# A change to a kernel

A Trainium2 kernel in Tile. Each change is traced through the code before it is run; then its result is given, and at the end why.

## The inputs

From the reference program:

~~~python
D_MODEL = 1024
BATCH = 1
SEQ = 1024
DEPTH = 1
DEC_BATCH = 8
DEC_SEQ = 16
PAST_LEN = 1024
CHUNK = 64
Q_BLOCK = 128
M_EXPAND = 2
D_INNER = M_EXPAND * D_MODEL
M_HEADDIM = 64
M_HEADS = D_INNER // M_HEADDIM
M_GROUPS = 8
M_HPG = M_HEADS // M_GROUPS
D_STATE = 128
CONV_K = 4
CONV_DIM = D_INNER + 2 * M_GROUPS * D_STATE
SSD_CHUNK = CHUNK
A_HEADS = 16
A_HEADDIM = 64
D_ATTN = A_HEADS * A_HEADDIM
IN_SIZES = (D_INNER, CONV_DIM, M_HEADS, D_ATTN, D_ATTN, D_ATTN, A_HEADS, D_ATTN, D_MODEL, D_MODEL)
D_IN = D_INNER + CONV_DIM + M_HEADS + 4 * D_ATTN + A_HEADS + 2 * D_MODEL
DN_ALPHA = (2 * DEPTH) ** 0.25
DN_BETA = (8 * DEPTH) ** -0.25
LN_EPS = 1e-5
RMS_EPS = 1e-5
kernel_name = 'hybrid_ssd_fox_stream_step'
~~~

The reference program's inputs, by name, type and shape:

~~~text
x_prompt: float32 [1, 1024, 1024]
x_sample: float32 [8, 16, 1024]
cache_k: float32 [1, 8, 1024, 16, 64]
cache_v: float32 [1, 8, 1024, 16, 64]
cache_logf: float32 [1, 8, 1024, 16]
state_ssm: float32 [1, 8, 32, 64, 128]
state_conv: float32 [1, 8, 3, 4096]
w_in: float32 [1, 1024, 12336]
conv_w: float32 [1, 4, 4096]
conv_b: float32 [1, 4096]
dt_bias: float32 [1, 32]
a_log: float32 [1, 32]
d_skip: float32 [1, 32]
mnorm_w: float32 [1, 2048]
b_f: float32 [1, 16]
b_merge: float32 [1, 2048]
w_br_m: float32 [1, 2048, 1024]
w_br_a: float32 [1, 1024, 1024]
w_out: float32 [1, 1024, 1024]
ln_g: float32 [1, 1024]
ln_b: float32 [1, 1024]
~~~

## The kernel

This version passes the check below. Parts that the changes do not touch are left out, as marked.

~~~python
from contextlib import ExitStack
import numpy as np
import concourse.bacc as bacc
import concourse.bass as bass
import concourse.tile as tile
from concourse import mybir
from concourse._compat import with_exitstack
from concourse.bass_utils import run_bass_kernel_spmd
F32 = mybir.dt.float32
F32R = mybir.dt.float32r
BF16 = mybir.dt.bfloat16
AF = mybir.ActivationFunctionType
ALU = mybir.AluOpType
PSUM = bass.MemoryType.PSUM
DRAM = bass.MemoryType.DRAM
P = 128
D = 1024
KT = 8
SEQ = 1024
NB = 8
NS = 8
T = SEQ + P
CW = 384
# ... lines 24 to 35 left out
def in_tiles():
    order = []
    for g in range(8):
        at = {"z0": Z0 + 256 * g, "z1": Z0 + 256 * g + 128, "x0": XS0 + 256 * g, "x1": XS0 + 256 * g + 128,
              "b": B0 + 128 * g, "c": C0 + 128 * g}
        order += [(at[n], 0.5 if n[0] == "z" else None) for n in GROUP_ORDER]
    gates = [(MM0 + 128 * j, 0.5) for j in range(8)] + [(MA0 + 128 * j, 0.5) for j in range(8)]
    order += gates[:GATES_SSD]
    for hp in range(8):
# ... lines 45 to 48 left out
CONST_COLS = {}
def constants():
    i = np.arange(P)
    st, t = i // 16, i % 16
    same = st[:, None] == st[None, :]
    parts = {
        "tri": i[:, None] <= i[None, :],
        "bd": same & (i[:, None] <= i[None, :]),
        "smask": st[:, None] == np.arange(8)[None, :],
# ... lines 58 to 61 left out
        "bdgt": same & (i[:, None] > i[None, :]),
    }
    out = []
    for group in (parts, late):
        at = 0
        for n, a in group.items():
            CONST_COLS[n] = (at, a.shape[1])
            at += a.shape[1]
        out.append(np.ascontiguousarray(np.concatenate(list(group.values()), 1).astype(np.float32)))
    return out
def masks():
# ... lines 73 to 81 stand in the diff
        self.gen, self.wait, self.later = None, 0.0, []
    def start(self, gen):
        self.drain()
        self.gen, self.wait = gen, 1.0
    def step(self):
        try:
            self.wait += next(self.gen)
        except StopIteration:
            self.gen = None
    def tick(self):
        for item in self.later[:]:
# ... lines 93 to 99 left out
    def after(self, ticks, fn):
        self.later.append([ticks, fn])
    def drain(self):
        while self.gen is not None:
            self.step()
        while self.later:
            self.later.pop(0)[1]()
@with_exitstack
def trunk_step(ctx: ExitStack, tc: tile.TileContext, I, O):
    nc = tc.nc
    ve, ac, po, te, sy = nc.vector, nc.scalar, nc.gpsimd, nc.tensor, nc.sync
    dr = ctx.enter_context(tc.tile_pool(name="dr", bufs=1, space=DRAM))
    ps = ctx.enter_context(tc.tile_pool(name="ps", bufs=1, space=PSUM))
    cp = ctx.enter_context(tc.tile_pool(name="cp", bufs=1))
    wp = ctx.enter_context(tc.tile_pool(name="wp", bufs=2))
    flow = Flow()
    def pt(tag, name):
        return ps.tile([P, 512], F32, tag=tag, name=name, bufs=2)
    banks = ["d"]
    def bank(name):
        banks.append(banks.pop(0))
        return pt(banks[-1], name)
    def ch(c):
        return slice(c * CW, (c + 1) * CW)
    ym_d = dr.tile([16, P, T], F32, name="ym_d")
# ... lines 125 to 140 stand in the diff
    epst = cp.tile([P, 1], F32, name="epst")
    todo = [(I["wdtf"], None, KT * 48)]
    todo += [(I["wt"][i], scale, 1024) for i, (_, scale) in enumerate(in_tiles())]
    todo += [(I["wbr"][i], None, 1024) for i in range(24)]
    todo += [(I["w_out"][k], 0.5, 1024) for k in range(2)]
    raws, ready, count = [], [], [0]
    def fetch():
        if todo:
            src, scale, cols = todo.pop(0)
            i = count[0]
            count[0] += 1
            raw = wp.tile([P, 1024], F32, tag="wr", name=f"wr{i}")
            with tc.high_priority(6000 if i > 1 else 0):
                sy.dma_start(raw[:, :cols], src)
            raws.append((i, raw, scale, cols))
    def split(more=True):
        if not raws:
            return
        i, raw, scale, cols = raws.pop(0)
        hi = wp.tile([P, 1024], F32R, tag="wh", name=f"wh{i}")
        lo = wp.tile([P, 1024], F32R, tag="wl", name=f"wl{i}")
        with tc.high_priority(6000):
            if scale is None:
                ac.copy(hi[:, :cols], raw[:, :cols])
                po.tensor_tensor(lo[:, :cols], raw[:, :cols], hi[:, :cols].bitcast(F32), ALU.subtract)
            else:
                ac.mul(hi[:, :cols], raw[:, :cols], scale)
                ve.scalar_tensor_tensor(lo[:, :cols], raw[:, :cols], scale, hi[:, :cols].bitcast(F32),
                                        ALU.mult, ALU.subtract)
        ready.append((hi, lo))
        if more:
            fetch()
    def next_w():
        w = ready.pop(0)
        split()
        return w
    def passes(out, n, wcol, rhs):
        for k in range(n):
            wh, wl = wcol(k)
            xh, xl = rhs(k)
            te.matmul(out, wh, xh, start=(k == 0), stop=False)
            te.matmul(out, wh, xl, start=False, stop=False)
            te.matmul(out, wl, xh, start=False, stop=(k == n - 1))
# ... lines 184 to 186 left out
    def x_slots(name):
        return [(xp.tile([P, KT, CW], F32R, tag=f"xhi{c}", name=f"{name}h{c}"),
                 xp.tile([P, KT, CW], F32R, tag=f"xlo{c}", name=f"{name}l{c}")) for c in range(NCH)]
    def dense(rhs, evac, m=P):
        hi, lo = next_w()
        for c in range(NCH):
            d = bank(f"d{count[0]}_{c}")[:m, :CW]
# ... lines 194 to 196 left out
    X = x_slots("x")
    ssd_stack = ExitStack()
    s1 = ssd_stack.enter_context(tc.tile_pool(name="s1", bufs=1))
# ... lines 200 to 205 left out
    ones = s1.tile([P, 32], F32, name="ones")
# ... lines 207 to 209 left out
    cst = s1.tile([P, ncol], F32, name="cst")
    ceo = s1.tile([P, 2, 4, 2, 16], F32, name="ceo")
    def C(n):
        at, w = CONST_COLS[n]
        return cst[:, at:at + w]
    spa = ssd_stack.enter_context(tc.tile_pool(name="spa", bufs=1))
    lazy = {}
    pro_stack = ExitStack()
    pp = pro_stack.enter_context(tc.tile_pool(name="pp", bufs=1))
    dbf = pp.tile([48, 1], F32, name="dbf")
# ... lines 220 to 232 stand in the diff
    def CP(n):
        at, w = CONST_COLS[n]
        return cpro[:, at:at + w]
    fetch()
    split(more=False)
    ve.memset(sgn[0:32, :], 1.0)
    ve.memset(sgn[32:48, :], -1.0)
    for c in range(NCH):
        for h in range(4):
            k = slice(2 * h, 2 * h + 2)
            xr = pp.tile([P, 2, CW], F32, tag="xr", name=f"xr{c}_{h}", bufs=4)
            sy.dma_start(xr[:], I["xT"][c][:, k, :])
            ac.copy(X[c][0][:, k, :], xr[:])
            ve.tensor_tensor(X[c][1][:, k, :], xr[:], X[c][0][:, k, :].bitcast(F32), ALU.subtract)
        if c == 0:
            sy.dma_start(dbf[:], I["dtfb"])
    fetch()
    sy.dma_start(ident[:], I["ident"])
    sy.dma_start(cst[:], I["const"])
    sy.dma_start(cpro[:], I["const2"])
    sy.dma_start(alog[:], I["a_log"].to_broadcast([P, 32]))
    sy.dma_start(dsk[:], I["d_skip"].to_broadcast([P, 32]))
    sy.dma_start(mcol[:], I["mnorm"])
# ... lines 256 to 262 stand in the diff
    dense(X, evac_dtf, m=48)
    def tables():
        po.memset(ones[:], 1.0)
        po.memset(fones[:], 1.0)
# ... lines 267 to 274 stand in the diff
        ve.tensor_scalar(cw[:], cw[:], 0.5, None, ALU.mult)
        ve.tensor_scalar(cb[:], cb[:], 0.5, None, ALU.mult)
        ac.activation(alog[:], alog[:], AF.Exp)
        yield 1
        tp = pt("t", "dtft")
        for b in range(9):
            te.transpose(tp[:, b * 48:(b + 1) * 48], dtf[:, b * P:(b + 1) * P], ident[0:48, 0:48])
        W9 = 9 * 48
        u, e, s, s2, pl = (pp.tile([P, W9], F32, name=n) for n in ("u", "e", "s", "s2", "pl"))
        ve.tensor_copy(u[:], tp[:, :W9])
        ac.activation(e[:], u[:], AF.Abs)
        ac.activation(e[:], e[:], AF.Exp, scale=-1.0)
        ve.tensor_scalar(s[:], e[:], 2.0, None, ALU.add)
        ve.reciprocal(s[:], s[:])
        ve.tensor_tensor(s[:], s[:], e[:], ALU.mult)
        ve.tensor_tensor(s2[:], s[:], s[:], ALU.mult)
        ve.tensor_scalar(pl[:], s2[:], 1.0 / 17, 1.0 / 15, ALU.mult, ALU.add)
        for n in (13, 11, 9, 7, 5, 3, 1):
            ve.tensor_tensor(pl[:], pl[:], s2[:], ALU.mult)
            ve.tensor_scalar(pl[:], pl[:], 1.0 / n, None, ALU.add)
        ve.tensor_tensor(pl[:], pl[:], s[:], ALU.mult)
        ve.tensor_scalar(u[:], u[:], 0.0, None, ALU.max)
        ve.scalar_tensor_tensor(u[:], pl[:], 2.0, u[:], ALU.mult, ALU.add)
        uv = u[:].rearrange("p (b c) -> p b c", c=48)
        ve.tensor_copy(dtm[:], uv[:, :, 0:32])
        ve.scalar_tensor_tensor(catm[:, :, 0:32], dtm[:], -1.0,
                                alog[:, None, :].to_broadcast([P, 9, 32]), ALU.mult, ALU.mult)
        ve.tensor_scalar(catm[:, :, 32:48], uv[:, :, 32:48], -1.0, None, ALU.mult)
        sy.dma_start(O["logf"], catm[:, :, 32:48])
        yield 8
        ve.memset(sfx[:, SEQ:SEQ + 1], 0.0)
        for q in range(1, -1, -1):
            d = pt("u", f"sfx{q}")
            for j in range(4):
                te.matmul(d[:, j * P:(j + 1) * P], clf[:, 4 * q + j, :], CP("trige"), start=True, stop=True)
            for j in range(3, -1, -1):
                b = 4 * q + j
                ve.tensor_scalar(sfx[:, b * P:(b + 1) * P], d[:, j * P:(j + 1) * P],
                                 sfx[:, (b + 1) * P:(b + 1) * P + 1], None, ALU.add)
            yield 4
        po.tensor_scalar(nsf[:], sfx[:, 1:SEQ + 1], -1.0, None, ALU.mult)
        sy.dma_start(cs_d[:, 0:SEQ], nsf[:])
        yield 20
        cf = catm[:].rearrange("p b c -> p (b c)")
        q1 = pt("y", "q1")
        te.matmul(q1[:, :384], C("tri"), cf[:, :384], start=True, stop=True)
# ... lines 321 to 326 stand in the diff
        te.matmul(q2[:, :384], CP("trigt"), cf[:, :384], start=True, stop=True)
        te.matmul(q2[:, 384:432], CP("bdgt"), cf[:, 384:432], start=True, stop=True)
        q2v = q2[:, :432].rearrange("p (b c) -> p b c", c=48)
        ac.activation(wdt[:], q2v[:, :, 0:32], AF.Exp)
        ma = pp.tile([P, 8, 32], F32, name="ma")
        ve.tensor_tensor(ma[:], catm[:, 8:9, 0:32].to_broadcast([P, 8, 32]),
                         C("smask")[:, :, None].to_broadcast([P, 8, 32]), ALU.mult)
        yield 2
# ... lines 335 to 340 stand in the diff
        te.matmul(q4[:, :256], fones[:], ma[:].rearrange("p b h -> p (b h)"), start=True, stop=True)
        ac.activation(eas[:], q4[:, :256].rearrange("p (b h) -> p b h", h=32), AF.Exp)
        yield 2
        for c in range(NCH):
            d = pt("t", f"fm{c}")
            for j in range(3):
                b = 3 * c + j
                te.matmul(d[:48, j * P:(j + 1) * P], catm[:, b, :], C("tri") if b < 8 else C("bd"),
# ... lines 349 to 366 stand in the diff
            raw = spa.tile([P, PAD + 256 + 8 * SW], F32, tag="raw", name=f"raw{name}_{c}", bufs=5)
            acc = spa.tile([P, CW], F32, tag="acc", name=f"acc{name}_{c}", bufs=16)
            n = CW if c < 2 else 256
            w3, bias = cw[:, ct, 3:4], cb[:, ct:ct + 1]
            if c == 0:
                po.memset(raw[:, 0:PAD], 0.0)
            else:
                po.tensor_copy(raw[:, 0:PAD], raws_[-1][:, CW:CW + PAD])
            ac.copy(raw[:, PAD:PAD + n], d[:, :n])
            ac.activation(acc[:], d, AF.Identity, bias=bias, scale=w3)
            parts = [(acc[:, :n], lambda j: raw[:, j:j + n])]
            if c == 2:
                sv = raw[:, PAD + 256:].rearrange("p (b w) -> p b w", w=SW)
                po.tensor_copy(sv[:, :, 0:3], sconv.rearrange("p (b w) -> p b w", w=3))
                ac.copy(sv[:, :, 3:], d[:, 256:].rearrange("p (b w) -> p b w", w=16))
                parts.append((acc[:, 256:].rearrange("p (b w) -> p b w", w=16), lambda j: sv[:, :, j:j + 16]))
                po.tensor_copy(nconv[:, 0:3], raw[:, 256:259])
                po.tensor_copy(nconv[:, 3:].rearrange("p (b w) -> p b w", w=3), sv[:, :, 16:])
            for a, src in parts:
                for j in range(3):
                    ve.scalar_tensor_tensor(a, src(j), cw[:, ct, j:j + 1], a, ALU.mult, ALU.add)
            ac.activation(raw[:, :CW], acc[:], AF.Tanh)
            ve.scalar_tensor_tensor(acc[:], raw[:, :CW], 1.0, acc[:], ALU.add, ALU.mult)
            raws_.append(raw)
            out.append(acc)
        dense(X, evac)
        return out
    def silu_dense(pool, tag, name, bufs, whole=None):
        out = []
        def evac(c, d):
            if whole is None:
                z = pool.tile([P, CW], F32, tag=tag, name=f"{name}_{c}", bufs=bufs)[:]
# ... lines 399 to 401 left out
            ve.scalar_tensor_tensor(z, z, 1.0, d, ALU.add, ALU.mult)
            out.append(z)
        dense(X, evac)
        return out
    def group_dense(g):
# ... lines 407 to 409 left out
        ct = dict(x0=(2 * g, 0), x1=(2 * g + 1, 1), b=(16 + g, 2), c=(24 + g, 3))
        r = {}
        for n in GROUP_ORDER:
            if n[0] == "z":
                r[n] = silu_dense(spa, "z", f"z{g}{n}", 9)
            else:
                i, at = ct[n]
                r[n] = conv_dense(i, f"{g}{n}", sconv[:, at, :], nconv[:, at, :])
        sy.dma_start(O["conv"][g], nconv[:])
        return r
    def group(g, r):
# ... lines 421 to 424 left out
        hs = slice(4 * g, 4 * g + 4)
        Y = 2.25
        st = {"S": None}
        xdt, wx, bt, Sb, mm, ces, yps, cbms = {}, {}, {}, {}, {}, {}, {}, {}
        sqs = sp.tile([P, 3, CW], F32, tag="sqs", name=f"sqs{g}", bufs=1)
        def transp(b):
            c, js = b // 3, slice(b % 3 * P, (b % 3 + 1) * P)
            tp = pt("t", f"tp{g}_{b}")
            for i in range(2):
                te.transpose(tp[:, i * P:(i + 1) * P], xs[i][c][:, js], ident[:])
            te.transpose(tp[:, 256:384], Bf[c][:, js], ident[:])
# ... lines 436 to 444 left out
            parts = sp.tile([P, 768], F32R, tag="parts", name=f"parts{g}", bufs=1)
# ... lines 446 to 452 left out
        def stack():
            stk = sp.tile([112, 4, 384], F32R, tag="stk", name=f"stk{g}", bufs=1)
            src = up_d[g].rearrange("(q i t) c -> i t q c", q=4, i=2)
# ... lines 456 to 461 left out
        def cbt(c):
            cbp = pt("t", f"cb{g}_{c}")
            for j in range(3):
                js = slice(j * P, (j + 1) * P)
# ... lines 466 to 473 left out
        def states(c):
            blks = range(3 * c, min(3 * c + 3, 8))
            dS = []
            for j, b in enumerate(blks):
                if j % 2 == 0:
                    d = pt("u", f"dS{g}_{b}")
                at = slice(256 * (j % 2), 256 * (j % 2) + 256)
# ... lines 481 to 484 left out
                Sn = sp.tile([P, 4, 64], F32, tag="S", name=f"S{g}_{b}", bufs=4)
# ... lines 486 to 491 left out
        def rows(c, i):
# ... lines 493 to 512 left out
        def readout(c, i):
            yp = pt("y", f"y{g}_{c}_{i}")
            for j in range(3):
                b, js = 3 * c + j, slice(j * P, (j + 1) * P)
# ... lines 517 to 552 left out
        def sample_decay(q):
            sv = s0[:].rearrange("p b (h d) -> p b h d", h=4)
            for bb in range(2 * q, 2 * q + 2):
                po.tensor_tensor(sv[:, bb], sv[:, bb],
                                 eas[:, bb, hs][:, :, None].to_broadcast([P, 4, 64]), ALU.mult)
        def sample_state(h, stk):
            sv = s0[:].rearrange("p (h q i) c -> p h i q c", h=2, i=2)
            for i in range(2):
                up = pt("u", f"up{g}_{h}_{i}")
                rows_ = slice(64 * i, 64 * i + 48)
                for q in range(2):
                    te.matmul(up[:, 256 * q:256 * q + 256], stk[rows_, 2 * h + q, 0:128],
                              stk[rows_, 2 * h + q, 128:384], start=True, stop=True)
                part = sv[:, h, i]
                ve.tensor_tensor(part, part, up[:].rearrange("p (q c) -> p q c", q=2), ALU.add)
        rows(0, 0)
        rows(0, 1)
        for c in range(NCH):
            for j in range(3):
                transp(3 * c + j)
                yield Y
                if c and j == 0:
                    for i in range(2):
                        readout(c - 1, i)
                        rows(c, i)
                        yield Y
            cbt(c)
            yield Y
            if c == 2:
                stk = stack()
                sample_out()
                yield Y
            decay(c, 0)
            yield Y
# ... lines 587 to 590 left out
            yield Y
            decay(c, 1)
            yield Y
        readout(2, 0)
        yield Y
        readout(2, 1)
        yield Y
        for h in range(2):
            sample_state(h, stk)
            yield Y
        sy.dma_start(O["ssm_s"][g], s0[:])
        sy.dma_start(O["ssm_p"][g], st["S"][:])
        pss = pt("u", f"ss{g}")
        for c in range(NCH):
            te.matmul(pss[32 * c:32 * c + 32, :CW], ones[:], sqs[:, c, :], start=True, stop=True)
        srow = sp.tile([P, CW], F32, tag="yt", name=f"srow{g}", bufs=2)
        ac.copy(srow[:96, :], pss[:96, :CW])
        for c in range(NCH):
            sy.dma_start(ss_d[g:g + 1, ch(c)], srow[32 * c:32 * c + 1, :])
    def gate_dense(j, pool, tag, bufs):
        def evac(c, d):
            t = pool.tile([P, CW], F32, tag=tag, name=f"gate{j}_{c}", bufs=bufs)
            ac.activation(t[:], d, AF.Tanh, bias=bcol[:, j:j + 1])
            sy.dma_start(gate_d[j][:, ch(c)], t[:])
        dense(X, evac)
    def halves(c):
        n = CW if c < 2 else 256
        return slice(0, n), slice(c * CW, c * CW + n)
    def pair_dense(hp):
        fp = lazy["fp"]
# ... lines 621 to 627 stand in the diff
                tp = pt("y", f"vt{hp}_{c}")
                for j in range(3):
                    te.transpose(tp[:, j * P:(j + 1) * P], vf[:, j * P:(j + 1) * P], ident[:])
                ac.copy(vt[:, 3 * c:3 * c + 3, :], tp[:, :CW].rearrange("p (b d) -> p b d", b=3))
            flow.after(2, turn)
        dense(X, evac_v)
        gs = r["gs"] = fp.tile([P, T], F32, tag="gs", name=f"gs{hp}", bufs=2)
        silu_dense(fp, None, None, None, whole=gs)
        qst = r["qst"] = [fp.tile([P, SEQ], F32R, tag=f"qst{e}", name=f"qst{hp}_{e}", bufs=1) for e in range(2)]
        qbd = r["qbd"] = fp.tile([P, 8, 2, 16], F32, tag="qbd", name=f"qbd{hp}", bufs=2)
        po.memset(qbd[:], 0.0)
        def evac_q(c, d):
            a, b = halves(c)
            for e in range(2):
                hr = slice(64 * e, 64 * e + 64)
                lr = slice(64 - 64 * e, 128 - 64 * e)
                ac.copy(qst[e][hr, b], d[hr, a])
                ve.tensor_tensor(qst[e][lr, b], d[hr, a], qst[e][hr, b].bitcast(F32), ALU.subtract)
                if c == 2:
                    ve.tensor_copy(qbd[hr, :, e, :], d[hr, 256:].rearrange("p (b w) -> p b w", w=16))
        dense(X, evac_q)
        kh = r["kh"] = [fp.tile([P, SEQ], F32R, tag=f"kh{e}", name=f"kh{hp}_{e}", bufs=1) for e in range(2)]
        kl = r["kl"] = [fp.tile([P, SEQ], F32R, tag=f"kl{e}", name=f"kl{hp}_{e}", bufs=1) for e in range(2)]
# ... lines 651 to 657 stand in the diff
                po.tensor_copy(knew[:], kf[:, 256:])
            for e in range(2):
                hr = slice(64 * e, 64 * e + 64)
                lr = slice(64 - 64 * e, 128 - 64 * e)
                ac.copy(kh[e][hr, b], d[hr, a])
                ve.tensor_tensor(kl[e][hr, b], d[hr, a], kh[e][hr, b].bitcast(F32), ALU.subtract)
                sy.dma_start(kh[e][lr, b].bitcast(F32), kh[e][hr, b].bitcast(F32))
                sy.dma_start(kl[e][lr, b].bitcast(F32), kl[e][hr, b].bitcast(F32))
        dense(X, evac_k)
# ... lines 667 to 722 stand in the diff
                for j in range(m):
                    te.transpose(tp[:, j * P:(j + 1) * P], prob[:, (b0 + j) * P:(b0 + j + 1) * P], ident[:])
                src = tp[:, :m * P].rearrange("p (b d) -> p b d", b=m)
                if (i + turn) % 2:
                    ac.copy(PT[:, b0:b0 + m, :], src)
# ... lines 728 to 766 stand in the diff
            if i == 2:
                te.matmul(sps[:, :P], ident_bf[:], mask_bf[:, half, :], start=True, stop=False)
            kc = kvs.pop(0) if i < 2 else None
            for j in range(4):
                ql = qbd[:, 4 * half + j].rearrange("p e q -> p (e q)")
# ... lines 772 to 782 stand in the diff
                s["o"] = pt("u", f"so{hp}_{half}")
            vc = kvs.pop(0)
            for kb in range(4 * part, (4, 9)[part]):
                for j in range(4):
                    rhs = vc[:, j, (kb % 4) * P:(kb % 4) * P + P] if kb < 8 else vt[:, 8, :]
# ... lines 788 to 794 stand in the diff
            te.transpose(tp[:, :P], st[half]["os"][:], ident[:])
            tv = tp[:, :P].rearrange("p (b e q) -> p b e q", b=4, e=2)
            gv = gs[:, SEQ + 64 * half:SEQ + 64 * half + 64].rearrange("p (b q) -> p b q", b=4)
# ... lines 798 to 848 stand in the diff
    pro_stack.close()
    lazy["spb"] = ssd_stack.enter_context(tc.tile_pool(name="spb", bufs=1))
    for g in range(1, 8):
        flow.start(group(g - 1, r))
        r = group_dense(g)
    flow.start(group(7, r))
    for j in range(GATES_SSD):
        gate_dense(j, spa, "z", 9)
    flow.drain()
# ... lines 858 to 870 stand in the diff
    mg = ExitStack()
    accp = mg.enter_context(tc.tile_pool(name="accp", bufs=1))
    acc = accp.tile([P, 8, T], F32, name="acc")
    m2 = ExitStack()
    mp = m2.enter_context(tc.tile_pool(name="mp", bufs=1))
    ssr = mp.tile([P, 72], F32, name="ssr")
    sy.dma_start(ssr[:], ss_d[:].rearrange("g t -> (g t)").rearrange("(p j) -> p j", p=P))
    ac.activation(ssr[:], ssr[:], AF.Sqrt, bias=epst[:], scale=1.0 / 256)
    ve.reciprocal(ssr[:], ssr[:])
    sy.dma_start(rs_d[:].rearrange("g t -> (g t)").rearrange("(p j) -> p j", p=P), ssr[:])
    rb = {}
    def load_rows(src_y, kts, slots, norm):
        for i, kt in enumerate(kts):
            y = mp.tile([P, T], F32, tag="yr", name=f"yr{norm}{kt}", bufs=2)
            sy.dma_start(y[:], src_y[kt])
            if norm:
                g = kt // 2
                if kt % 2 == 0 or not rb:
                    rb[0] = mp.tile([P, T], F32, tag="rsb", name=f"rsb{kt}", bufs=1)
                    sy.dma_start(rb[0][:], rs_d[g:g + 1, :].to_broadcast([P, T]))
                ve.scalar_tensor_tensor(y[:], y[:], mcol[:, kt:kt + 1], rb[0][:], ALU.mult, ALU.mult)
            for c in range(NCH):
                h, l = slots[c][0][:, i, :], slots[c][1][:, i, :]
                ac.copy(h, y[:, ch(c)])
                ve.tensor_tensor(l, y[:, ch(c)], h.bitcast(F32), ALU.subtract)
            yield 3
    def a_slots(name):
        return [(mp.tile([P, 4, CW], F32R, tag=f"ahi{c}", name=f"{name}h{c}"),
                 mp.tile([P, 4, CW], F32R, tag=f"alo{c}", name=f"{name}l{c}")) for c in range(NCH)]
    def quarter(slots, evac):
        for u in range(4):
            wh, wl = next_w()
            for jj in range(2):
                for c in range(NCH):
                    d = bank(f"dq{count[0]}_{jj}_{c}")[:, :CW]
                    at = jj * 512
                    passes(d, 4, lambda k: (wh[:, at + k * P:at + k * P + P], wl[:, at + k * P:at + k * P + P]),
# ... lines 908 to 914 left out
    for j in range(GATES_SSD + GATES_FOX, 16):
        gate_dense(j, mp, "gt", 4)
# ... lines 917 to 919 left out
    quarter(A0, lambda j, c, d: ac.copy(acc[:, j, ch(c)], d))
# ... lines 921 to 923 left out
    whole(B0s, lambda j, c, d: ve.tensor_tensor(acc[:, j, ch(c)], acc[:, j, ch(c)], d, ALU.add))
    flow.drain()
    gt = {}
    def gate_in(j, c):
        t = mp.tile([P, CW], F32, tag="gt", name=f"g{j}_{c}", bufs=4)
        sy.dma_start(t[:], gate_d[j][:, ch(c)])
        return t
    def evac_m(j, c, d):
        a = acc[:, j, ch(c)]
        t = gate_in(j, c)
        ve.tensor_tensor(a, a, d, ALU.add)
        ve.scalar_tensor_tensor(a, t[:], 1.0, a, ALU.add, ALU.mult)
# ... lines 936 to 954 left out
        raw = wp.tile([P, 1024], F32, tag="wr", name=f"wor{k}")
# ... lines 956 to 964 left out
    for c in range(NCH):
# ... lines 966 to 972 left out
        for j in range(3):
            b = 3 * c + j
            js = slice(j * P, (j + 1) * P)
            r = op.tile([P, D], F32, tag="r", name=f"r{b}", bufs=3)
            w = 512 if b < 8 else 256
            st = op.tile([P, 4, 6], F32, tag="st", name=f"st{b}", bufs=2)
# ... lines 979 to 997 left out
def host_inputs(a):
    f = {k: np.asarray(v) for k, v in a.items()}
    c = np.ascontiguousarray
    I = {}
# ... lines 1002 to 1005 left out
    def cols(m, at, n=P):
# ... lines 1007 to 1012 left out
    def half(m):
# ... lines 1014 to 1039 left out
def host_outputs(r):
# ... lines 1041 to 1045 left out
    kp, ks = heads(r["k"])
# ... lines 1047 to 1059 left out
    I = {n: nc.dram_tensor(f"in_{n}", a.shape, mybir.dt.from_np(a.dtype), kind="ExternalInput").ap()
         for n, a in arrays.items()}
# ... lines 1062 to 1066 left out
~~~

## The check

Each version is built for the chip and then run in the instruction-level simulator with its race detector on. The run must end, and the outputs must be finite and agree with the reference within bounds. A version can fail by a data race, a semaphore race, a deadlock, NaN or inf, wrong values, a read of memory that it has not written, or a refusal by the build. The simulator fills memory that was never written with NaN and refuses most reads of bytes that still belong to an earlier tile. Tile gives a tile its slot at its first write; tiles of one tag take their slots in the order in which the code first writes them, while other ready work may be reordered; a deadlock over slots is found when the kernel is built.

## Change 1, to the kernel above

~~~diff
--- before.py
+++ after.py
@@ -73,9 +73,10 @@
     i = np.arange(P)
     st, t = i // 16, i % 16
     b4, q = i // 32, i % 16
-    out = [i[None, :] > i[:, None]]
+    out = []
     for half in range(2):
         out.append(~((st[None, :] == (4 * half + b4)[:, None]) & (t[None, :] <= q[:, None])))
+    out += [np.ones((P, P), bool), i[:, None] > i[None, :], np.zeros((P, P), bool)]
     return np.ascontiguousarray(np.stack([np.where(m, BIG, 0.0) for m in out], 1).astype(np.float32))
 class Flow:
     def __init__(self):
@@ -125,16 +126,15 @@
     ya_d = dr.tile([8, P, T], F32, name="ya_d")
     ss_d = dr.tile([8, T], F32, name="ss_d")
     rs_d = dr.tile([8, T], F32, name="rs_d")
-    cp_d = dr.tile([16, SEQ], F32, name="cp_d")
+    mn_d = dr.tile([8, 4, 2, 256], F32, name="mn_d")
     cs_d = dr.tile([P, SEQ + P], F32, name="cs_d")
     up_d = dr.tile([8, P, 768], F32, name="up_d")
     ac_d = dr.tile([32, T], F32, name="ac_d")
-    rc_d = dr.tile([8, 16, P], F32, name="rc_d")
+    rc_d = dr.tile([8, 4, 2, 256], F32, name="rc_d")
     gate_d = dr.tile([16, P, T], F32, name="gate_d")
     ident = cp.tile([P, P], F32, name="ident")
     ident_bf = cp.tile([P, P], BF16, name="ident_bf")
-    mask_bf = cp.tile([P, 2, P], BF16, name="mask_bf")
-    pmask = cp.tile([P, P], F32, name="pmask")
+    ckt = cp.tile([P, 8, 16], F32, name="ckt")
     dcol = cp.tile([P, 16], F32, name="dcol")
     mcol = cp.tile([P, 16], F32, name="mcol")
     bcol = cp.tile([P, 16], F32, name="bcol")
@@ -220,13 +220,13 @@
     sgn = pp.tile([48, 1], F32, name="sgn")
     alog = pp.tile([P, 32], F32, name="alog")
     dsk = pp.tile([P, 32], F32, name="dsk")
-    mk = pp.tile([P, 3, P], F32, name="mk")
     clf = pp.tile([P, 8, P], F32, name="clf")
     sfx = pp.tile([P, SEQ + 1], F32, name="sfx")
     nsf = pp.tile([P, SEQ], F32, name="nsf")
     catm = pp.tile([P, 9, 48], F32, name="catm")
     dtf = pp.tile([48, T], F32, name="dtf")
-    ff = pp.tile([16, T], F32, name="ff")
+    ff = pp.tile([16, P], F32, name="ff")
+    pre = pp.tile([P, 8, 16], F32, name="pre")
     acf = pp.tile([32, T], F32, name="acf")
     cpro = pp.tile([P, I["const2"].shape[1]], F32, name="cpro")
     fones = pp.tile([P, P], F32, name="fones")
@@ -256,7 +256,6 @@
     sy.dma_start(bcol[:], I["b_merge"])
     sy.dma_start(cw[:], I["conv_w"])
     sy.dma_start(cb[:], I["conv_b"])
-    sy.dma_start(mk[:], I["masks"])
     sy.dma_start(clf[:], I["cache_logf"])
     def evac_dtf(c, d):
         ve.tensor_scalar(dtf[:, ch(c)], d, dbf[:, 0:1], sgn[:, 0:1], ALU.add, ALU.mult)
@@ -267,8 +266,6 @@
         po.memset(ceo[:], 0.0)
         po.memset(epst[:], EPS)
         ac.copy(ident_bf[:], ident[:])
-        ac.copy(mask_bf[:], mk[:, 1:3, :])
-        ac.copy(pmask[:], mk[:, 0, :])
         ve.tensor_copy(dcol[0:64, :], dsk[0:64, :].rearrange("p (c e) -> p c e", e=2)[:, :, 0])
         ve.tensor_copy(dcol[64:128, :], dsk[64:128, :].rearrange("p (c e) -> p c e", e=2)[:, :, 1])
         ve.tensor_scalar(bcol[:], bcol[:], 0.5, None, ALU.mult)
@@ -321,6 +318,7 @@
         te.matmul(q1[:, 384:432], C("bd"), cf[:, 384:432], start=True, stop=True)
         q1v = q1[:, :432].rearrange("p (b c) -> p b c", c=48)
         ve.tensor_scalar(nacum[:], q1v[:, :, 0:32], -1.0, None, ALU.mult)
+        ve.tensor_copy(ckt[:], q1v[:, 0:8, 32:48])
         ac.activation(xac[:], q1v[:, 8, 0:32], AF.Exp)
         yield 2
         q2 = pt("y", "q2")
@@ -335,6 +333,10 @@
         q3 = pt("y", "q3")
         te.matmul(q3[:, :384], fones[:], cf[:, :384], start=True, stop=True)
         q3v = q3[:, :384].rearrange("p (b c) -> p b c", c=48)
+        ve.memset(pre[:, 0, :], 0.0)
+        for b in range(1, 8):
+            ve.tensor_tensor(pre[:, b, :], pre[:, b - 1, :], q3v[:, b - 1, 32:48], ALU.add)
+        ve.tensor_tensor(ckt[:], ckt[:], pre[:], ALU.add)
         ac.activation(ea[:], q3v[:, :, 0:32], AF.Exp)
         yield 2
         q4 = pt("y", "q4")
@@ -349,18 +351,12 @@
                           start=True, stop=True)
             ac.copy(acf[:, ch(c)], d[0:32, :CW])
             sy.dma_start(ac_d[:, ch(c)], acf[:, ch(c)])
-            for j in range(3):
-                b = 3 * c + j
-                bs = slice(b * P, (b + 1) * P)
-                if 0 < b < 8:
-                    ve.tensor_scalar(ff[:, bs], d[32:48, j * P:(j + 1) * P], ff[:, b * P - 1:b * P], None, ALU.add)
-                else:
-                    ve.tensor_copy(ff[:, bs], d[32:48, j * P:(j + 1) * P])
+            if c == 2:
+                ve.tensor_copy(ff[:], d[32:48, 256:384])
             yield 3
-        sy.dma_start(cp_d[:], ff[:, :SEQ])
         csv = cs_d[:].rearrange("(hp b e) k -> hp b e k", b=8, e=2)
         for b in range(8):
-            sy.dma_start(csv[:, b, :, SEQ:], ff[:, SEQ:])
+            sy.dma_start(csv[:, b, :, SEQ:], ff[:])
     def conv_dense(ct, name, sconv, nconv):
         out, raws_ = [], []
         def evac(c, d):
@@ -621,7 +617,7 @@
         r = {}
         vt = r["vt"] = fp.tile([P, 9, P], F32, tag="vt", name=f"vt{hp}", bufs=2)
         def evac_v(c, d):
-            vf = fp.tile([P, CW], F32, tag="kv1", name=f"vf{hp}_{c}", bufs=4)
+            vf = fp.tile([P, CW], F32, tag="kv1", name=f"vf{hp}_{c}", bufs=3)
             ac.copy(vf[:], d)
             sy.dma_start(O["v"][hp][:, ch(c)], vf[:])
             def turn():
@@ -651,7 +647,7 @@
         knew = r["knew"] = fp.tile([P, P], F32, tag="knew", name=f"knew{hp}", bufs=2)
         def evac_k(c, d):
             a, b = halves(c)
-            kf = fp.tile([P, CW], F32, tag="kv1", name=f"kf{hp}_{c}", bufs=4)
+            kf = fp.tile([P, CW], F32, tag="kv1", name=f"kf{hp}_{c}", bufs=3)
             ac.copy(kf[:], d)
             sy.dma_start(O["k"][hp][:, ch(c)], kf[:])
             if c == 2:
@@ -667,56 +663,106 @@
         return r
     def pair(hp, r):
         fp = lazy["fp"]
+        X_ = mybir.AxisListType.X
         vt, gs, qst, qbd, kh, kl, knew = (r[n] for n in ("vt", "gs", "qst", "qbd", "kh", "kl", "knew"))
-        cbias = []
-        for e in range(2):
-            t = fp.tile([P, SEQ], F32, tag="cbias", name=f"cbias{hp}_{e}", bufs=2)
-            h = 2 * hp + e
-            sy.dma_start(t[:], cp_d[h:h + 1, :].to_broadcast([P, SEQ]))
-            cbias.append(t)
-        rsum = fp.tile([P, 8, 2], F32, tag="rsum", name=f"rsum{hp}", bufs=2)
+        rsum = fp.tile([P, 4, 16], F32, tag="rsum", name=f"rsum{hp}", bufs=1)
         def kv(src, name):
             t = fp.tile([P, 4, 512], F32, tag="kv", name=name, bufs=2)
             sy.dma_start(t[:], src)
             return t
         kvs = [kv(I["cache_k"][hp, 0, i], f"kc{hp}_0_{i}") for i in range(2)]
-        def reduce_to(prob, ks, sps, bias, mn, i):
-            ve.tensor_tensor_reduce(prob[:, ks], sps, bias, scale=1.0, scalar=3.0e38, op0=ALU.add, op1=ALU.min,
-                                    accum_out=mn[:, i:i + 1])
-        def softmax(prob, n, mn, k, sums):
-            at = 0
-            if k > 1:
-                ve.tensor_reduce(mn[:, 3:4], mn[:, 0:k], mybir.AxisListType.X, ALU.min)
-                at = 3
-            ac.activation(prob[:, :n], prob[:, :n], AF.Exp, bias=mn[:, at:at + 1], scale=-1.0, accum_out=sums)
-        def new_rows(name):
-            return (fp.tile([P, T], F32, tag="prob", name=f"p{name}", bufs=3),
-                    fp.tile([P, 4], F32, tag="mn", name=f"mn{name}", bufs=6))
-        def scores(qb, e):
-            prob, mn = new_rows(f"{hp}_{qb}_{e}")
-            n = (qb + 1) * P
-            ql = qst[e][:, qb * P:(qb + 1) * P]
-            last = fp.tile([P, P], F32, tag="last", name=f"last{hp}_{qb}_{e}", bufs=2)
-            po.tensor_tensor(last[:], cbias[e][:, n - P:n], pmask[:], ALU.add)
-            pieces = 0
-            for k0 in range(0, n, 512):
-                wr = min(512, n - k0)
-                w = max(256, wr)
-                sps = pt("t", f"s{hp}_{qb}_{e}_{k0}")
-                te.matmul(sps[:, :w], ql, kh[e][:, k0:k0 + w], start=True, stop=False)
-                te.matmul(sps[:, :w], ql, kl[e][:, k0:k0 + w], start=False, stop=True)
-                full = min(wr, n - P - k0)
-                if full:
-                    ks = slice(k0, k0 + full)
-                    reduce_to(prob, ks, sps[:, :full], cbias[e][:, ks], mn, pieces)
-                    pieces += 1
-                if k0 + wr == n:
-                    reduce_to(prob, slice(n - P, n), sps[:, wr - P:wr], last[:], mn, pieces)
-                    pieces += 1
-            softmax(prob, n, mn, pieces, rsum[:, qb, e:e + 1])
-            return prob
+        S, minr, mb = {}, {}, {}
+        def rows_of(j):
+            tag, n = ("st8", 8) if j == 3 else ("st6", 6)
+            if j == 0:
+                for e in range(2):
+                    S[0, e] = S[1, e][:, 4:6, :]
+                return
+            for e in range(2):
+                t = fp.tile([P, n, 256], F32, tag=tag, name=f"st{hp}_{j}_{e}", bufs=2)
+                S[j, e] = t[:, 0:2 * j + 2, :] if j > 1 else t
+        def scores(j, i):
+            if i == 0:
+                rows_of(j)
+            qs = slice(256 * j, 256 * j + 256)
+            for e in range(2):
+                h = 2 * hp + e
+                sps = pt("t", f"s{hp}_{j}_{e}_{i}")
+                for x in range(2):
+                    ks = slice((2 * i + x) * P, (2 * i + x + 1) * P)
+                    o = sps[:, 256 * x:256 * x + 256]
+                    te.matmul(o, kh[e][:, ks], qst[e][:, qs], start=True, stop=False)
+                    te.matmul(o, kl[e][:, ks], qst[e][:, qs], start=False, stop=True)
+                for x in range(2):
+                    kb = 2 * i + x
+                    o, col = sps[:, 256 * x:256 * x + 256], ckt[:, kb, h:h + 1]
+                    if i == j:
+                        at = 2 + 1 - x
+                        ve.scalar_tensor_tensor(S[j, e][:, kb, :], o, col,
+                                                mask_bf[:, at:at + 2, :].rearrange("p a q -> p (a q)"),
+                                                ALU.add, ALU.add)
+                    else:
+                        ac.activation(S[j, e][:, kb, :], o, AF.Identity, bias=col)
+            if i == 0:
+                S[j, "f"] = fp.tile([P, 2, 256], F32, tag="fold", name=f"fm{hp}_{j}", bufs=1)
+            for e in range(2):
+                f = S[j, "f"][:, e, :]
+                for kb in (2 * i, 2 * i + 1)[i == 0:]:
+                    ve.tensor_tensor(f, S[j, e][:, 0, :] if kb == 1 else f, S[j, e][:, kb, :], ALU.min)
+        def turn(f, out, op, name):
+            t = fp.tile([P, 256], F32, tag="turn", name=f"t{name}", bufs=1)
+            ve.transpose(t[:], f)
+            ve.tensor_reduce(out, t[:].rearrange("p (b k) -> p b k", k=32), X_, op)
+        def across(src, m, op, name):
+            tp = pt("y", f"ac{name}{hp}")
+            te.transpose(tp[:m, :P], src, ident[:])
+            row = fp.tile([64, 32], F32, tag="row", name=f"row{name}{hp}", bufs=2)
+            ve.tensor_reduce(row[:m, :], tp[:m, :P].rearrange("p (g q) -> p q g", g=4), X_, op)
+            return row
+        def mins(j, at, unit):
+            if unit not in minr:
+                minr[unit] = fp.tile([P, 2, 16], F32, tag="minr", name=f"minr{hp}_{unit}", bufs=2)
+            for e in range(2):
+                turn(S[j, "f"][:, e, :], minr[unit][:, at, 8 * e:8 * e + 8], ALU.min, f"m{hp}_{j}_{e}")
+        def share(unit, js):
+            n, j0 = len(js), js[0]
+            row = across(minr[unit][:, 0:n, :].rearrange("p j b -> p (j b)"), 16 * n, ALU.min, f"m{unit}_")
+            sy.dma_start(mn_d[hp, j0:j0 + n].rearrange("j e (b q) -> (j e b) q", q=32), row[:16 * n, :])
+            t = fp.tile([P, 2 if unit == "a" else 1, 2, 256], F32, tag="mb" if unit == "b" else "mb2",
+                        name=f"mb{hp}_{unit}", bufs=1)
+            sy.dma_start(t[:, 0:n], mn_d[hp, j0:j0 + n].rearrange("j e q -> (j e q)")[None].to_broadcast([P, 512 * n]))
+            for i, j in enumerate(js):
+                mb[j] = t[:, i]
+        def weights(j, part, parts):
+            n = 2 * j + 2
+            k0, k1 = n * part // parts, n * (part + 1) // parts
+            for e in range(2):
+                w = S[j, e][:, k0:k1, :]
+                eng = ve if j < 2 else po
+                eng.tensor_tensor(w, w, mb[j][:, e, None, :].to_broadcast([P, k1 - k0, 256]), ALU.subtract)
+                ac.activation(w, w, AF.Exp, scale=-1.0)
+        def values(j, part=0, parts=1):
+            n = 2 * j + 2
+            if part == 0:
+                S[j, "o"] = pt("u", f"o{hp}_{j}")
+            o = S[j, "o"]
+            for kb in range(n * part // parts, n * (part + 1) // parts):
+                q0 = P if kb == n - 1 else 0
+                for e in range(2):
+                    te.matmul(o[64 * e:64 * e + 64, q0:256], vt[:, kb, 64 * e:64 * e + 64], S[j, e][:, kb, q0:256],
+                              start=(kb == 0), stop=(kb == n - 1))
+            if part == parts - 1:
+                qs = slice(256 * j, 256 * j + 256)
+                ve.tensor_tensor(gs[:, qs], gs[:, qs], o[:, :256], ALU.mult)
+        def sums(j):
+            n = 2 * j + 2
+            for e in range(2):
+                f = fp.tile([P, 256], F32, tag="sfold", name=f"fs{hp}_{j}_{e}", bufs=1)
+                for kb in range(1, n):
+                    po.tensor_tensor(f[:], S[j, e][:, 0, :] if kb == 1 else f[:], S[j, e][:, kb, :], ALU.add)
+                turn(f[:], rsum[:, j, 8 * e:8 * e + 8], ALU.add, f"s{hp}_{j}_{e}")
         def turned(prob, nb, name, turn):
-            PT = fp.tile([P, 9, P], F32, tag="PT", name=f"PT{name}", bufs=3)
+            PT = fp.tile([P, 9, P], F32, tag="st6", name=f"PT{name}", bufs=2)
             for i, b0 in enumerate(range(0, nb, 4)):
                 m = min(4, nb - b0)
                 tp = pt("y", f"tp{name}_{b0}")
@@ -728,39 +774,27 @@
                 else:
                     ve.tensor_copy(PT[:, b0:b0 + m, :], src)
             return PT
-        def values(qb, PTs):
-            o = pt("u", f"o{hp}_{qb}")
-            for kb in range(qb + 1):
-                for e in range(2):
-                    te.matmul(o[64 * e:64 * e + 64, :P], vt[:, kb, 64 * e:64 * e + 64], PTs[e][:, kb, :],
-                              start=(kb == 0), stop=(kb == qb))
-            qs = slice(qb * P, (qb + 1) * P)
-            ve.tensor_tensor(gs[:, qs], gs[:, qs], o[:, :P], ALU.mult)
-        rows = [(qb, e) for qb in range(8) for e in range(2)]
-        probs, PTs = {}, {}
-        for i in range(len(rows) + 4):
-            if i < len(rows):
-                probs[i] = scores(*rows[i])
-                yield YF
-            if 0 <= i - 2 < len(rows):
-                qb, e = rows[i - 2]
-                PTs[i - 2] = turned(probs.pop(i - 2), qb + 1, f"{hp}_{qb}_{e}", e)
-                yield YF
-            if i >= 4 and i % 2 == 1 and i - 5 < len(rows):
-                values(rows[i - 5][0], (PTs.pop(i - 5), PTs.pop(i - 4)))
-                yield YF
-        ve.reciprocal(rsum[:], rsum[:])
-        yield YF
+        def reduce_to(prob, ks, sps, bias, mn, i):
+            ve.tensor_tensor_reduce(prob[:, ks], sps, bias, scale=1.0, scalar=3.0e38, op0=ALU.add, op1=ALU.min,
+                                    accum_out=mn[:, i:i + 1])
+        def softmax(prob, mn, sums):
+            ve.tensor_reduce(mn[:, 3:4], mn[:, 0:3], X_, ALU.min)
+            ac.activation(prob[:], prob[:], AF.Exp, bias=mn[:, 3:4], scale=-1.0, accum_out=sums)
         st = {}
-        def s_bias(half):
+        biases = {}
+        def s_bias(half, i):
+            if (half, i) in biases or half > 1:
+                return
             r0 = hp * 16 + half * 8
-            t = fp.tile([P, T], F32, tag="sbias", name=f"sb{hp}_{half}", bufs=1)
-            sy.dma_start(t[:], cs_d[r0:r0 + 8, None, :].to_broadcast([8, 16, T]))
-            return t
+            w = 512 if i < 2 else P
+            t = biases[half, i] = fp.tile([P, w], F32, tag="sbias", name=f"sb{hp}_{half}_{i}", bufs=2)
+            sy.dma_start(t[:], cs_d[r0:r0 + 8, None, 512 * i:512 * i + w].to_broadcast([8, 16, w]))
         def s_scores(half, i):
             if i == 0:
-                prob, mn = new_rows(f"s{hp}_{half}")
-                st[half] = dict(prob=prob, mn=mn, bias=s_bias(half))
+                prob = fp.tile([P, T], F32, tag="st8", name=f"ps{hp}_{half}", bufs=2)
+                mn = fp.tile([P, 4], F32, tag="mn", name=f"mns{hp}_{half}", bufs=4)
+                st[half] = dict(prob=prob, mn=mn)
+            s_bias(half, i)
             s = st[half]
             w = 512 if i < 2 else P
             sps = pt("t", f"ss{hp}_{half}_{i}")
@@ -772,11 +806,15 @@
                 te.matmul(sps[32 * j:32 * j + 32, :w], ql, kc[:, j, :] if i < 2 else knew[:],
                           start=(i < 2), stop=True)
             ks = slice(512 * i, 512 * i + w)
-            reduce_to(s["prob"], ks, sps[:, :w], s["bias"][:, ks], s["mn"], i)
+            reduce_to(s["prob"], ks, sps[:, :w], biases[half, i][:], s["mn"], i)
             if i == 2:
                 s["sums"] = fp.tile([P, 1], F32, tag="ssum", name=f"ssum{hp}_{half}", bufs=2)
-                softmax(s["prob"], T, s["mn"], 3, s["sums"][:])
+                softmax(s["prob"], s["mn"], s["sums"][:])
                 ve.reciprocal(s["sums"][:], s["sums"][:])
+            if i == 0:
+                s_bias(half, 1)
+            elif half == 0 or i == 1:
+                s_bias(half + (i == 2), (i + 1) % 3)
         def s_values(half, part):
             s = st[half]
             if part == 0:
@@ -788,7 +826,7 @@
                     te.matmul(s["o"][32 * j:32 * j + 32, :P], s["PT"][:, kb, 32 * j:32 * j + 32], rhs,
                               start=(kb == 0), stop=(kb == 8))
             if part == 1:
-                s["os"] = fp.tile([P, P], F32, tag="os", name=f"os{hp}_{half}", bufs=2)
+                s["os"] = fp.tile([P, P], F32, tag="os", name=f"os{hp}_{half}", bufs=1)
                 ve.tensor_scalar(s["os"][:], s["o"][:, :P], s["sums"][:, 0:1], None, ALU.mult)
         def s_out(half):
             tp = pt("y", f"sot{hp}_{half}")
@@ -798,51 +836,72 @@
             for e in range(2):
                 hr = slice(64 * e, 64 * e + 64)
                 ve.tensor_tensor(gv[hr], gv[hr], tv[hr, :, e, :], ALU.mult)
-        s_scores(0, 0)
-        kvs.append(kv(I["cache_k"][hp, 1, 0], f"kc{hp}_1_0"))
-        yield YS
-        s_scores(0, 1)
-        kvs.append(kv(I["cache_k"][hp, 1, 1], f"kc{hp}_1_1"))
-        yield YS
-        s_scores(0, 2)
-        rt = pt("y", f"rt{hp}")
-        te.transpose(rt[:16, :P], rsum[:].rearrange("p b e -> p (b e)"), ident[:])
-        rts = fp.tile([16, P], F32, tag="rts", name=f"rts{hp}", bufs=2)
-        ac.copy(rts[:], rt[:16, :P])
-        sy.dma_start(rc_d[hp], rts[:])
-        yield YS
-        s_scores(1, 0)
-        kvs.append(kv(I["cache_v"][hp, 0, 0], f"vc{hp}_0_0"))
-        yield YS
-        st[0]["PT"] = turned(st[0]["prob"], 9, f"s{hp}_0", 0)
-        yield YS
-        s_scores(1, 1)
-        kvs.append(kv(I["cache_v"][hp, 0, 1], f"vc{hp}_0_1"))
-        yield YS
-        s_scores(1, 2)
-        rb = fp.tile([P, 8, P], F32, tag="sbias", name=f"rb{hp}", bufs=1)
-        for e in range(2):
-            sy.dma_start(rb[64 * e:64 * e + 64, :, :],
-                         rc_d[hp].rearrange("(b e) q -> e b q", e=2)[e][None].to_broadcast([64, 8, P]))
-        yield YS
-        s_values(0, 0)
-        kvs.append(kv(I["cache_v"][hp, 1, 0], f"vc{hp}_1_0"))
-        yield YS
-        st[1]["PT"] = turned(st[1]["prob"], 9, f"s{hp}_1", 1)
-        yield YS
-        s_values(0, 1)
-        kvs.append(kv(I["cache_v"][hp, 1, 1], f"vc{hp}_1_1"))
-        yield YS
-        po.tensor_tensor(gs[:, :SEQ], gs[:, :SEQ], rb[:].rearrange("p b q -> p (b q)"), ALU.mult)
-        s_out(0)
-        yield YS
-        s_values(1, 0)
-        yield YS
-        s_values(1, 1)
-        yield YS
-        s_out(1)
+        def more_k(half, i):
+            kvs.append(kv(I["cache_k"][hp, half, i], f"kc{hp}_{half}_{i}"))
+        def more_v(half, i):
+            kvs.append(kv(I["cache_v"][hp, half, i], f"vc{hp}_{half}_{i}"))
+        def turn_s(half):
+            st[half]["PT"] = turned(st[half]["prob"], 9, f"s{hp}_{half}", half)
+        def norms():
+            row = across(rsum[:].rearrange("p j b -> p (j b)"), 64, ALU.add, "s")
+            ve.reciprocal(row[:], row[:])
+            sy.dma_start(rc_d[hp].rearrange("j e (b q) -> (j e b) q", q=32), row[:])
+            for i in range(2):
+                rb = S["rb", i] = fp.tile([P, 2, 256], F32, tag="sbias", name=f"rb{hp}_{i}", bufs=2)
+                for e in range(2):
+                    sy.dma_start(rb[64 * e:64 * e + 64],
+                                 rc_d[hp][2 * i:2 * i + 2, e, :][None].to_broadcast([64, 2, 256]))
+        def normed():
+            for i in range(2):
+                qs = slice(512 * i, 512 * i + 512)
+                po.tensor_tensor(gs[:, qs], gs[:, qs], S["rb", i][:].rearrange("p j q -> p (j q)"), ALU.mult)
+        s_bias(0, 0)
+        plan = [
+            (0.0, (scores, 3, 0)),
+            (1.3, (scores, 3, 1)),
+            (2.6, (scores, 3, 2)),
+            (3.9, (scores, 3, 3), (mins, 3, 0, "b")),
+            (5.2, (scores, 1, 0)),
+            (6.5, (scores, 1, 1), (mins, 1, 1, "a")),
+            (7.2, (share, "b", (3,))),
+            (7.8, (scores, 0, 0), (mins, 0, 0, "a")),
+            (10.5, (weights, 3, 0, 4)),
+            (11.5, (share, "a", (0, 1))),
+            (12.0, (weights, 3, 1, 4)),
+            (13.5, (weights, 3, 2, 4), (values, 3, 0, 4)),
+            (15.0, (weights, 3, 3, 4), (values, 3, 1, 4)),
+            (15.6, (weights, 1, 0, 1), (weights, 0, 0, 1)),
+            (16.5, (values, 3, 2, 4)),
+            (18.0, (values, 3, 3, 4)),
+            (18.5, (values, 1)),
+            (19.2, (values, 0), (sums, 3)),
+            (19.9, (scores, 2, 0)),
+            (21.1, (scores, 2, 1)),
+            (22.3, (scores, 2, 2), (mins, 2, 0, "c")),
+            (23.5, (s_scores, 0, 0), (more_k, 1, 0), (sums, 1), (sums, 0)),
+            (24.8, (s_scores, 0, 1), (more_k, 1, 1)),
+            (26.0, (share, "c", (2,))),
+            (27.0, (s_scores, 0, 2)),
+            (28.5, (s_scores, 1, 0), (more_v, 0, 0), (weights, 2, 0, 3)),
+            (30.0, (s_scores, 1, 1), (more_v, 0, 1), (weights, 2, 1, 3)),
+            (31.5, (s_scores, 1, 2), (weights, 2, 2, 3)),
+            (32.5, (values, 2, 0, 3)),
+            (34.0, (values, 2, 1, 3)),
+            (35.5, (values, 2, 2, 3), (sums, 2)),
+            (36.5, (turn_s, 0)),
+            (38.5, (turn_s, 1)),
+            (40.0, (s_values, 0, 0), (more_v, 1, 0)),
+            (41.5, (s_values, 0, 1), (more_v, 1, 1), (norms,)),
+            (43.5, (s_values, 1, 0), (s_out, 0)),
+            (45.0, (s_values, 1, 1), (normed,)),
+            (46.5, (s_out, 1)),
+        ]
+        for i, (at, *fns) in enumerate(plan):
+            if i:
+                yield at - plan[i - 1][0]
+            for fn, *args in fns:
+                fn(*args)
         sy.dma_start(ya_d[hp], gs[:])
-    YF, YS = 0.55, 1.4
     flow.start(tables())
     r = group_dense(0)
     flow.drain()
@@ -858,13 +917,18 @@
     ssd_stack.close()
     fox_stack = ExitStack()
     lazy["fp"] = fp = fox_stack.enter_context(tc.tile_pool(name="fp", bufs=1))
+    mask_bf = fp.tile([P, 5, P], BF16, name="mask_bf")
+    for at, n in ((0, 2), (2, 3)):
+        mk = fp.tile([P, n, P], F32, tag="sbias", name=f"mk{at}", bufs=2)
+        sy.dma_start(mk[:], I["masks"][:, at:at + n, :])
+        po.tensor_copy(mask_bf[:, at:at + n, :], mk[:])
     r = pair_dense(0)
     for hp in range(1, 8):
         flow.start(pair(hp - 1, r))
         r = pair_dense(hp)
     flow.start(pair(7, r))
     for j in range(GATES_SSD, GATES_SSD + GATES_FOX):
-        gate_dense(j, fp, "kv1", 4)
+        gate_dense(j, fp, "kv1", 3)
     flow.drain()
     fox_stack.close()
     banks += ["t", "y", "u"]
~~~

### Trace

1. The hunks in order.
- `masks()`: now five planes, 0 and 1 for the sample halves, 2 all BIG, 3 BIG where key > query, 4 zero.
- DRAM: `cp_d` goes, `mn_d` comes, `rc_d` is reshaped. `cp` pool: `mask_bf` and `pmask` go, `ckt` comes.
- `pp` pool: `mk` goes, `ff` shrinks to 128 columns, `pre` comes. The load of `mk` and two copies go.
- `tables()`: `ckt` from `q1v`, prefix `pre` from `q3v`, `ff` only from block 8.
- `kv1` goes from 4 to 3 buffers.
- `pair()`: scores are held key-major in `st8`/`st6` (2 slots each). New tags are `fold`, `turn`, `sfold`, `row`, `minr`, `mb`, `mb2`; `sbias` is now two small slots; `PT` moves to `st6`, the sample `prob` to `st8`. A `plan` list replaces the loops.
- Fox set-up: `mask_bf` in `fp`, filled through `sbias`.

2. Tables. `ckt` takes `q1v[:, 0:8, 32:48]`, the in-block cumulative of the f columns. `pre[:, b]` = `pre[:, b-1]` + total of block b-1, from b = 1 to 7; plane 0 is memset first. Each VectorE add has one PSUM input at most. `q3` covers 384 = 8 × 48 columns. `ff` takes `d[32:48, 256:384]` at c = 2, which is block 8, as the `csv` writes want. This closes.

3. Masks. For i == j, x = 0 gives `at` 3, planes 3 and 4: triangular for the first 128 queries, zero for the rest. x = 1 gives planes 2 and 3: all BIG, then triangular. Both fit a 256-query block. `mask_bf` is written for 0:2 and 2:5 before `pair_dense(0)`. The sample path reads `mask_bf[:, half, :]`, planes 0 and 1. Correct.

4. Space. Does `fp` still fit?
- New bytes per partition: vt 9216, gs 9216, kv1 4608, qst 8192, qbd 2048, kh/kl 16384, knew 1024, rsum 256, kv 16384, st8 16384, st6 12288, fold 2048, turn 1024, row 256, minr 256, mb and mb2 6144, sfold 1024, sbias 4096, mn 64, ssum 8, os 512, mask_bf 1280. Total 112712.
- Old: vt/gs 18432, kv1 6144, qst 8192, qbd 2048, kh/kl 16384, knew 1024, cbias 8192, rsum 128, kv 16384, prob 13824, mn 96, last 1024, PT 13824, sbias 4608, rts 1024, ssum 8, os 1024. Total 112360.
- `fp` grows by 352 and `cp` drops by 1024 − 512 = 512, so the net is 160 bytes less. Space closes.

5. PSUM. In `scores` the group at columns 0:256 has ended before the one at 256:512 starts in the same bank. The Trainium skill's PSUM page says `first_mm` clears bits and not data, so the first result survives. In `values`, e = 0 and e = 1 write partitions 0–63 and 64–127, different quadrants, and the last kb adds only to columns 128:256, already started at kb = 0. This closes.

6. Block transposes. `ve.transpose` on [128, 256] works in 32×32 blocks. The reduce over k = 32 leaves, for each of 8 blocks b, query 32b + q at partition 32g + q. `across` turns the [128, 16n] result and reduces over g: row (j, e, b), column q. The DMA pattern `(j e b) q` matches. Index arithmetic holds.

7. Slots of `st6`, two buffers. In plan order:
- 5.2 `scores(1, 0)`: S[1,0] and S[1,1] take both slots.
- 7.8 `scores(0, 0)`: `S[0, e] = S[1, e][:, 4:6, :]`, so S[0,e] lives in the same tiles. j = 1 uses planes 0–3 and j = 0 uses 4–5, no overlap.
- 18.5 `values(1)` and 19.2 `values(0)` read them.
- 19.9 `scores(2, 0)` creates S[2,0] and S[2,1] in `st6`; their first writes need those slots.
- 23.5 `(sums, 1), (sums, 0)` still read S[1,e] and S[0,e].

So the request for S[2] stands ahead of the last readers of S[1]. Can the scheduler run those readers early? Ready work may move ahead, so this alone does not settle it.

8. Do the readers depend on anything behind S[2]? `sums(1)`, e = 0: the `po.tensor_tensor` adds fill fs_1_0 in `sfold`, `bufs=1`. After `sums(3)` at 19.2 has finished, its slot is free and these adds can run. Then `turn(f[:], ...)` needs a tile of tag `turn`, also `bufs=1`. For e = 1, fs_1_1 needs the single `sfold` slot, so fs_1_0 must have been read by its `ve.transpose` first.

9. Order of tag `turn`. Code order of first writes after `sums(3)`: tm_2_0 and tm_2_1 from `(mins, 2, 0, "c")` at 22.3, then ts_1_0, ts_1_1, ts_0_0, ts_0_1 at 23.5. Tiles of one tag are first written in code order, so ts_1_0 must come after tm_2_0 and tm_2_1. tm_2_0 transposes `S[2, "f"][:, 0, :]`, which is the minimum over S[2,0], planes 0 to 5. Those planes need S[2,0] to hold an `st6` slot.

10. Closing the chain:
- S[2,0] waits for either S[1,0] or S[1,1] to be released.
- S[1,1] is read by the adds of fs_1_1, which wait for fs_1_0 to leave `sfold`.
- fs_1_0 leaves only after the transpose into ts_1_0, which waits its turn behind tm_2_0.
- tm_2_0 waits for data of S[2,0].
- S[1,0] is no way out: S[0,0] is a view of it and is read by fs_0_0, which comes after fs_1_1 in `sfold`.

Both `st6` slots are therefore held for ever. Could `fold` or `minr` offer a way round? `fold` for j = 2 is filled only from S[2]; `minr` "c" is written only by the blocked reduce. The cycle does not depend on engine timing or on how `pair` interleaves with `pair_dense`, since the single generator fixes the order of these calls.

11. Compare the earlier stage for the same shape. `sums(3)` at 19.2 uses `turn` after tm_3, tm_1 and tm_0, all already satisfiable, and `st8` is next wanted by `s_scores(0, 0)` at 23.5, after `sums(3)`. That part closes. `PT` in `st6` at 36.5 comes after `values(2)` and `sums(2)`, also in order. Only the S[1] to S[2] handover is circular.

12. Weighing. Masks, tables, PSUM groups, index maps and space all close. The slot cycle through `st6`, `sfold` and `turn` is certain for hp = 0 and every later pair, and is met while slots are handed out at build time, before any value or race could be seen. The forecast is a deadlock found by the build.

Verdict before the run: it deadlocks (chance of passing: 4 in 100).

### Result

The version deadlocked.

~~~text
DeadlockException: Deadlock detected!
Tile qbd2_11648 (needed by I-11649, InstMemset from kernel.py::634) is waiting for a slot of tag 'qbd' of pool 'fp' (bufs=2); all of that tag's slots are held by qbd0_9922, qbd1_10645.
Tile kc0_1_0_10670 (needed by I-10671, InstDMACopy from kernel.py::671) is waiting for a slot of tag 'kv' of pool 'fp' (bufs=2); all of that tag's slots are held by kc0_0_0_10154, kc0_0_1_10156.
Tile sb0_0_2_10708 (needed by I-10709, InstDMACopy from kernel.py::791) is waiting for a slot of tag 'sbias' of pool 'fp' (bufs=2); all of that tag's slots are held by sb0_0_0_10158, sb0_0_1_10668.
Tile fs0_1_1_10679 (needed by I-10680, InstTensorTensor from kernel.py::762) is waiting for a slot of tag 'sfold' of pool 'fp' (bufs=1); all of that tag's slots are held by fs0_1_0_10672.
Tile st0_2_0_10561 (needed by I-10568, InstActivation from kernel.py::705) is waiting for a slot of tag 'st6' of pool 'fp' (bufs=2); all of that tag's slots are held by st0_1_0_10285, st0_1_1_10286.
Tile s0_2_0_1_10592 (needed by I-10593, InstMatmult from kernel.py::694) is waiting for a slot of tag 't' of pool 'ps' (bufs=2); all of that tag's slots are held by s0_2_0_0_10563, s0_2_1_0_10570.
Tile wh63_10867 (needed by I-10869, InstTensorCopy from kernel.py::164) is waiting for a slot of tag 'wh' of pool 'wp' (bufs=2); all of that tag's slots are held by wh61_10406, wh62_10647.
Tile wr65_11147 (needed by I-11148, InstDMACopy from kernel.py::154) is waiting for a slot of tag 'wr' of pool 'wp' (bufs=2); all of that tag's slots are held by wr63_10651, wr64_10871.
Tile qst1_0_10643 (needed by I-10744, InstTensorCopy from kernel.py::640) is waiting for a slot of tag 'qst0' of pool 'fp' (bufs=1); all of that tag's slots are held by qst0_0_9920.
Tile d64_2_10807 (needed by I-10808, InstMatmult from kernel.py::181) is waiting for a slot of tag 'd' of pool 'ps' (bufs=2); all of that tag's slots are held by d64_0_10653, d64_1_10748.
[cut]
~~~

## Trying a fix

Steps 7 to 10 found this: `st0_2_0` waits for `st6`, held by `st0_1_0` and `st0_1_1`, while `fs0_1_1` waits for `sfold`, held by `fs0_1_0`. A repair must place the calls `(sums, 1)` and `(sums, 0)` ahead of `(scores, 2, 0)` in `plan`.

~~~diff
--- before.py
+++ after.py
@@ -875,9 +875,9 @@
             (18.0, (values, 3, 3, 4)),
             (18.5, (values, 1)),
-            (19.2, (values, 0), (sums, 3)),
+            (19.2, (values, 0), (sums, 3), (sums, 1), (sums, 0)),
             (19.9, (scores, 2, 0)),
             (21.1, (scores, 2, 1)),
             (22.3, (scores, 2, 2), (mins, 2, 0, "c")),
-            (23.5, (s_scores, 0, 0), (more_k, 1, 0), (sums, 1), (sums, 0)),
+            (23.5, (s_scores, 0, 0), (more_k, 1, 0)),
             (24.8, (s_scores, 0, 1), (more_k, 1, 1)),
             (26.0, (share, "c", (2,))),
~~~

All tiles of `turn` and `sfold` for j = 3, 1 and 0 now come before any tile for j = 2, and their inputs are already exponentiated. Both `st6` slots then free before S[2] asks for them. No space is added. `st8`, `fold`, `mb2`, `kv` and `sbias` close in plan order. What remains is a fault the build hid, such as a race or the `values` accumulation whose last block covers only columns 128:256; that weighs little. Chance of passing: 85 in 100.

The patched version passed the check.

The run confirms the build no longer deadlocks and the outputs agree; the patched version was not run on a chip. The patch cures the fault, keeping the new layout and every slot count. The word "must" in the try is too strict: by the code, `(sums, 1)` and `(sums, 0)` placed after `(scores, 2, 0)` but ahead of `(mins, 2, 0, "c")` would also break this circle, since `ts_1_0` would no longer stand behind `tm_2_0`. That repair was not run.

## Why change 1 failed

The rule is the one stated with the check: tiles of one tag are first written in the order in which the code writes them. Other ready work may move ahead, but the first write of a later tile may not pass the first write of an earlier tile of its tag, whatever `bufs` is. Here the transpose that frees `fs_1_0` is the first write of `ts_1_0`, so it may not pass the first write of `tm_2_0`.

Before the change no such reader stood behind. Each row sum came from `accum_out=sums` in the `AF.Exp` activation, so `prob` needed no later fold. The other reader, `turned`, was called two rows after `scores`, within the three `prob` slots.

On a chip. The build stops while the instructions are being ordered, so no program exists and nothing reaches a chip.

The trace in hindsight. The forecast was right. Steps 7 to 10 decided it: the `st6` request ahead of its last readers, the single `sfold` slot, and the code order of `turn`. The printed message does not name `turn`; that link comes from the code. The other waits it prints, such as those of `kv`, `sbias` and `wh`, are likely stalled behind this circle.

The space sums of step 4 recount to 112712 and 112360, with `cp` 512 lower.

The patched version, which differs only in the place of the two sums, settles for the simulator the doubts closed in steps 2 to 6 and the other handovers of step 11. The trace named no second fault. That later pairs would also stop, as step 12 says, was not run.

To carry over. When a hand-written schedule reuses a tag's slots, list every reader of the old tiles, views included, placed after the new request. Then follow each reader through the scratch tiles that it needs. If it cannot finish before a scratch tile whose tag has an earlier tile, in code order, that itself waits for the new tile, the old tile stays held. This is so whatever the `bufs` of that scratch tag. When every slot of the reused tag is held in this way, the circle is closed.
